# A change to a kernel

A Trainium2 kernel in Tile. Each change is traced through the code before it is run; then its result is given, and at the end why.

## The inputs

From the reference program:

~~~python
D_MODEL = 1024
BATCH = 1
SEQ = 512
DEPTH = 1
CHUNK = 64
Q_BLOCK = 128
PLE_DIM = 256
D_MIX = D_MODEL
D_ATTN = D_MIX // 2
D_CONV = D_MIX - D_ATTN
N_HEADS_A = 4
HEAD_DIM_V = D_ATTN // N_HEADS_A
HEAD_DIM_QK = HEAD_DIM_V // 2
CONV_WIDTH = 3
N_IN_PARTS = 8
D_IN = 4 * D_ATTN + 4 * D_CONV
EPS = 1e-6
SUBLN_EPS = 1e-5
DEPTH_2 = 2
N_A_LAYERS = DEPTH_2 // 2
N_B_LAYERS = DEPTH_2 - N_A_LAYERS
CHUNK_2 = 128
A_WIDTH = 2 * D_MODEL
A_GROUPS = 8
A_GROUP_CH = A_WIDTH // A_GROUPS
HEAD_DIM = 64
N_Q_HEADS = D_MODEL // HEAD_DIM
N_KV_HEADS = 4
Q_PER_KV = N_Q_HEADS // N_KV_HEADS
B_WIDTH = N_Q_HEADS * HEAD_DIM
KV_WIDTH = N_KV_HEADS * HEAD_DIM
WINDOW = 128
BLOCK = 128
_drawn_inputs = setup_inputs
def setup_inputs(seed=0):
    out = dict(first_inputs(seed))
    for name, value in second_inputs(seed + 1).items():
        if name != "x":
            out[name + "_2"] = value
    return out
def setup_inputs(seed=0):
    import zlib
    import numpy as np
    out = dict(_drawn_inputs(seed))
    spreads = {}
    factors = {'lambda_k1': 2.773,
     'lambda_q2': 2.922,
     'subln_gain': 13.305,
     'post_norm_gain': 8.912,
     'ple_norm_gain': 17.183,
     'a_ln_g_2': 17.826,
     'a_ln_b_2': 42.163,
     'a_b_s_2': 4.994,
     'a_pre_g_2': 2.682,
     'a_post_g_2': 4.545,
     'kv_norm_g_2': 3.906,
     'b_sinks_2': 30.096,
     'b_pre_g_2': 4.098,
     'b_post_g_2': 17.644}
    for name, (base, spread) in spreads.items():
        noise = np.random.default_rng([zlib.crc32(name.encode()), seed]).standard_normal(out[name].shape)
        drawn = base * np.exp(spread * noise) if base else spread * noise
        out[name] = __import__('jax').numpy.asarray(drawn.astype(out[name].dtype))
    for name, factor in factors.items():
        out[name] = (out[name] * factor).astype(out[name].dtype)
    return out
~~~

## The kernel

This version passes the check below.

~~~python
import heapq
import math
from contextlib import ExitStack
import concourse.bass as bass
import concourse.tile as tile
from concourse import mybir
from concourse.masks import make_identity
from concourse._compat import with_exitstack
F32 = mybir.dt.float32
F32R = mybir.dt.float32r
AF = mybir.ActivationFunctionType
ALU = mybir.AluOpType
AX = mybir.AxisListType
PSUM = bass.MemoryType.PSUM
P = 128
T = 512
NT = T // P
KD = 8
EPS = 1e-6
SUBLN_EPS = 1e-5
NEG = -1e30
RING = 81
WRAW = 3
WHL = 3
AHEAD_RAW = 5
AHEAD_HL = 2
LAG_S = 2
F_HALF = 6
POOL_NORM = True
POOL_RES = ()
HB_AT = 7
POOL_ST6 = False
DENSE_B = (0, 1, 2, 3, 4, 5, 6, 7, 8, 9, 10, 11, 12, 13, 14, 15)
ORDER_B = tuple((pr, b) for pr in range(2) for b in range(4))
AHEAD_END = 1
H_START = 8000
LAM_AT = 40000
WIDE = ('an', 'n1', 'n3', 'n4', 'n6')
LAT = 130.0
KLATE = 3
BANKS = 7
PACE_A, PACE_B, PACE_LN, PACE_H = 4500, 3500, 8000, 7000
WARM = 10
V_PRE, V_POST, V_PLE, V_APRE, V_APOST, V_KV, V_BPRE = (8 * i for i in range(7))
V_LNG, V_LNB = 56, 72
V_SUB = 88
V_CONV = 89
NVEC = 101
H_NSL, H_ISL, H_QSC = 0, 16, 32
NCST = 40
HALF = (slice(0, 256), slice(256, 512))
SLOPE_A = [2.0 ** (-8 * (h + 1) / 4) for h in range(4)]
SLOPE_B = [2.0 ** (-8.0 * (h + 1) / 16) for h in range(16)]
R_SINK = 0
R_LAM = 16
NROW = 16 + 256
KEPT = [("a_w_out", i) for i in range(8 + 2 * (F_HALF - 4), 16)] + [("w_kv", i) for i in range(4)]
SEQ = (
    [("w_in", i) for i in (0, 1, 2, 3, 4, 5, 8, 9, 10, 11, 6, 7, 12, 13, 14, 15)]
    + [("w_in", 16 + 4 * part + h) for h in range(4) for part in range(4)]
    + [("w_out", i) for i in range(8)]
    + [("w_ple", i) for i in range(2)]
    + [("w_gate", i) for i in range(8)]
    + [("a_w_in", i) for i in range(16)]
    + [("a_w_in", 16 + 16 * z + f) for f in range(16) for z in range(2)]
    + [("a_w_out", i) for i in range(16)]
    + [("w_kv", i) for i in range(4)]
    + [("b_w_in", i) for i in DENSE_B]
    + [("b_w_out", i) for i in (*range(8), *range(8))]
)
KEPT = {i for i, w in enumerate(SEQ) if w in KEPT} | set(range(len(SEQ) - 2, len(SEQ)))
class Flow:
    def __init__(self):
        self.eng = dict(pe=0.0, dve=0.0, act=0.0, pool=0.0, dma=0.0, sp=0.0)
        self.ready = {}
        self.heap, self.conds = [], []
        self.seq = 0
    @property
    def t(self):
        return self.eng["pe"]
    def at(self, aps):
        return max((self.ready.get(a.tensor.name, 0.0) + LAT for a in aps), default=0.0)
    def op(self, engine, cost, out, ins, after=0.0):
        end = max(self.eng[engine], self.at(ins), after) + cost
        self.eng[engine] = end
        for o in out:
            self.ready[o.tensor.name] = end
    def spawn(self, gen):
        self.seq += 1
        self._step(gen, self.seq)
    def _step(self, gen, seq):
        try:
            w = next(gen)
        except StopIteration:
            return
        if callable(w):
            self.conds.append((w, seq, gen))
        else:
            at = self.t + w if isinstance(w, (int, float)) else self.at(w)
            heapq.heappush(self.heap, (at, seq, gen))
    def _poll(self):
        again = True
        while again:
            again = False
            for c in list(self.conds):
                if c[0]():
                    self.conds.remove(c)
                    self._step(c[2], c[1])
                    again = True
    def tick(self):
        while self.heap and self.heap[0][0] <= self.t:
            _, seq, gen = heapq.heappop(self.heap)
            self._step(gen, seq)
        self._poll()
    def until(self, cond):
        self._poll()
        while not cond():
            at, seq, gen = heapq.heappop(self.heap)
            self.eng["pe"] = max(self.t, at)
            self._step(gen, seq)
            self._poll()
    def drain(self):
        self.until(lambda: not self.heap and not self.conds)
@with_exitstack
def block(ctx: ExitStack, tc: tile.TileContext, xT, pT, w_in, w_out, w_ple, w_gate, a_w_in, a_w_out,
          w_kv, b_w_in, b_w_out, vecs, rows, bs_rows, gp_rows, csts, w_sT, tri, tabA, tabB, out):
    nc = tc.nc
    drams = dict(w_in=w_in, w_out=w_out, w_ple=w_ple, w_gate=w_gate, a_w_in=a_w_in, a_w_out=a_w_out,
                 w_kv=w_kv, b_w_in=b_w_in, b_w_out=b_w_out)
    const = ctx.enter_context(tc.tile_pool(name="const", bufs=1))
    ring = ctx.enter_context(tc.tile_pool(name="ring", bufs=RING))
    wraw = ctx.enter_context(tc.tile_pool(name="wraw", bufs=WRAW))
    whl = ctx.enter_context(tc.tile_pool(name="whl", bufs=WHL))
    small = ctx.enter_context(tc.tile_pool(name="small", bufs=6))
    psum = ctx.enter_context(tc.tile_pool(name="psum", bufs=8, space=PSUM))
    F = Flow()
    uid = [0]
    def nm(s):
        uid[0] += 1
        return f"{s}_{uid[0]}"
    def rt(name, dt=F32):
        return ring.tile([P, T], dt, tag="r", name=nm(name))
    def rt2(name):
        return rt(name + "h", F32R), rt(name + "l", F32R)
    live = [0]
    COUNTED = ("kv", "bsc", "btr", "bpv", "ht", "b_w_in")
    def pst(name):
        live[0] += name in COUNTED
        return psum.tile([P, T], F32, tag="ps", name=nm(name))
    def pfree(n=1):
        live[0] -= n
    def banks(n):
        return lambda: live[0] + n <= BANKS
    def sm(name, n):
        return small.tile([P, n], F32, tag=f"s{n}", name=nm(name))
    def size(a):
        return math.prod(a.shape[1:])
    def is_ap(*args):
        return [a for a in args if not isinstance(a, (int, float, type(None)))]
    def act(o, a, func, bias=0.0, scale=1.0, accum_out=None, after=0.0):
        nc.scalar.activation(o, a, func, bias=bias, scale=scale, accum_out=accum_out)
        ex = is_ap(bias, scale, accum_out)
        F.op("act", 80 + 0.84 * size(o) + 93 * len(ex), [o] + is_ap(accum_out), [a] + is_ap(bias, scale), after)
    def stt(o, a, sc, b, op0, op1):
        nc.vector.scalar_tensor_tensor(o, a, sc, b, op0, op1)
        F.op("dve", 70 + 1.04 * size(o) + 65 * len(is_ap(sc)), [o], [a, b] + is_ap(sc))
    def tt(o, a, b, op, after=0.0):
        nc.vector.tensor_tensor(o, a, b, op)
        F.op("dve", 70 + 1.04 * size(o), [o], [a, b], after)
    def ptt(o, a, b, op):
        nc.gpsimd.tensor_tensor(o, a, b, op)
        F.op("pool", 350 + 260 * size(o) if op == ALU.pow else 100 + 2.4 * size(o), [o], [a, b])
    def ts(o, a, s0, s1, op0, op1=None):
        if op1 is None:
            nc.vector.tensor_scalar(o, a, s0, None, op0)
        else:
            nc.vector.tensor_scalar(o, a, s0, s1, op0, op1)
        F.op("dve", 70 + 0.8 * size(o), [o], [a] + is_ap(s0, s1))
    def addmax(o, a, b, s0, mx):
        nc.vector.tensor_tensor_reduce(o, a, b, 1.0, s0, ALU.add, ALU.max, mx)
        F.op("dve", 90 + 1.04 * size(o), [o, mx], [a, b] + is_ap(s0))
    def recip(o, a):
        nc.vector.reciprocal(o, a)
        F.op("dve", 70 + 8 * size(o), [o], [a])
    def vcopy(o, a):
        nc.vector.tensor_copy(o, a)
        F.op("dve", 70 + 0.8 * size(o), [o], [a])
    def dma(q, o, a, kb=256):
        q.dma_start(o, a)
        F.eng["dma"] = max(F.eng["dma"], F.t) + kb * 2.9
        F.ready[o.tensor.name] = F.eng["dma"] + 2000
    def mm(o, a, b, start, stop, cost=None):
        nc.tensor.matmul(o, a, b, start=start, stop=stop)
        F.op("pe", cost or max(107.0, 2 + b.shape[-1] / 2.4), [o], [a, b])
    def mm3(o, a, b, first, last):
        (ah, al), (bh, bl) = a, b
        mm(o, ah, bh, first, False)
        mm(o, ah, bl, False, False)
        mm(o, al, bh, False, last)
    def transpose(o, a):
        nc.tensor.transpose(o, a, ident)
        F.op("pe", 114, [o], [a])
    raws, hls, wpos = {}, {}, [0, 0, 0, 0]
    def wsplit(n):
        raw = raws.pop(n)
        t0 = F.t
        if n in KEPT:
            his, los = [[rt("wk", F32R) for _ in range(2)] for _ in range(2)]
        else:
            hi = whl.tile([P, 1024], F32R, tag="hi", name=nm("whi"))
            lo = whl.tile([P, 1024], F32R, tag="lo", name=nm("wlo"))
            his, los = [[w[:, :512], w[:, 512:]] for w in (hi, lo)]
        for c in range(2):
            r = raw[:, c * 512:(c + 1) * 512]
            act(his[c], r, AF.Copy, after=t0)
            yield [his[c]]
            if wpos[3] < n:
                yield lambda: wpos[3] >= n
            tt(los[c], r, his[c].bitcast(F32), ALU.subtract, after=t0)
        def part(a, n):
            return his[a // 512][:, a % 512:a % 512 + n], los[a // 512][:, a % 512:a % 512 + n]
        hls[n] = part
        wpos[3] = n + 1
        wload(wpos[2] - 1)
    def wload(cur):
        while wpos[0] < min(len(SEQ), cur + AHEAD_RAW + 1) and wpos[3] >= wpos[0] - WRAW + 1:
            name, i = SEQ[wpos[0]]
            raw = wraw.tile([P, 1024], F32, tag="raw", name=nm("raw"))
            raws[wpos[0]] = raw
            if wpos[0] < 3:
                for k in range(2):
                    c = slice(k * 512, k * 512 + 512)
                    dma(nc.sync, raw[:, c], drams[name][i][:, c])
                    dma(nc.sync, x[2 * wpos[0] + k], xT[2 * wpos[0] + k])
                if wpos[0] == 2:
                    for k in (6, 7):
                        dma(nc.sync, x[k], xT[k])
                    for o, a in ((row, rows), (tbA, tabA), (cst, csts), (tbB, tabB)):
                        dma(nc.sync, o, a)
            else:
                dma(nc.sync, raw, drams[name][i], 512)
            wpos[0] += 1
    def wfill(cur):
        wload(cur)
        while wpos[1] < min(len(SEQ), cur + AHEAD_HL + 1 + (AHEAD_END if cur >= len(SEQ) - 6 else 0)):
            wpos[1] += 1
            F.spawn(wsplit(wpos[1] - 1))
    def wget(name, i):
        cur = wpos[2]
        assert SEQ[cur] == (name, i), (SEQ[cur], name, i)
        wfill(cur)
        wpos[2] += 1
        need(hls, cur)
        return hls.pop(cur)
    def need(d, *keys):
        F.until(lambda: all(k in d for k in keys))
        return d[keys[0]]
    def hneed(d, k, half):
        if half is None:
            return need(d, k)
        a = need(d, (k, half))
        return [t[:, HALF[half]] for t in a]
    def fm(name, c0, acts, n=KD, half=None, ws=None):
        if name in COUNTED:
            F.until(lambda: live[0] < 8)
        o = pst(name)
        if half is not None:
            o = o[:, HALF[half]]
        for k in range(n):
            if k % 8 == 0:
                w = ws[k // 8] if ws else wget(name, c0 + k // 8)
            a = hneed(acts, k, half)
            mm3(o, w(k % 8 * P, P), a, k == 0, k == n - 1)
            F.tick()
        return o
    def ko(name, c0, acts, n=KD, half=None):
        os = [pst(name) for _ in range(4)]
        if half is not None:
            os = [o[:, HALF[half]] for o in os]
        for k in range(n):
            if k % 2 == 0:
                w = wget(name, c0 + k // 2)
            a = hneed(acts, k, half)
            for i, (p, q) in enumerate(((0, 0), (0, 1), (1, 0)) if k == 0 else ()):
                for f in range(4):
                    mm(os[f], w(f * P, P)[p], a[q], i == 0, False)
            for f in range(4):
                if k:
                    mm3(os[f], w(k % 2 * 512 + f * P, P), a, False, k == n - 1)
                F.tick()
        return os
    def tm(name, c0, acts):
        os = [pst(name) for _ in range(NT)]
        for k in range(KD):
            if k % 2 == 0:
                w = wget(name, c0 + k // 2)
            a = need(acts, k)
            for t in range(NT):
                q = slice(t * P, (t + 1) * P)
                mm3(os[t], (a[0][:, q], a[1][:, q]), w(k % 2 * 512, 512), k == 0, k == KD - 1)
                F.tick()
        return os
    def gsplit(src, d, key, name, gain=None, dst=None):
        hi, lo = dst or rt2(name)
        if gain is None:
            act(hi, src, AF.Copy)
        else:
            act(hi, src, AF.Copy, scale=gain)
        yield [hi]
        if gain is None:
            tt(lo, src, hi.bitcast(F32), ALU.subtract)
        else:
            stt(lo, src, gain, hi.bitcast(F32), ALU.mult, ALU.subtract)
        if d is not None:
            d[key] = (hi, lo)
    class Stat:
        def __init__(self, n=KD, add2=None):
            self.total = n
            self.add2 = add2 or tt
            self.acc, self.n = [None] * 2, [0] * 2
        def add(self, src, half=None):
            c, hs = (slice(0, T), (0, 1)) if half is None else (HALF[half], (half,))
            sq = rt("sq")
            act(sq[:, c], src if src.shape[-1] == c.stop - c.start else src[:, c], AF.Square)
            yield [sq]
            n = self.n[hs[0]]
            for h in hs:
                self.n[h] += 1
            if n == 0:
                for h in hs:
                    self.acc[h] = sq
            else:
                a = self.acc[hs[0]]
                self.add2(a[:, c], a[:, c], sq[:, c], ALU.add)
    def cols(accs, n, eps, half=None):
        ts_ = range(NT) if half is None else (2 * half, 2 * half + 1)
        o = pst("st")
        for t in ts_:
            mm(o[:, t:t + 1], accs[t // 2][:, t * P:(t + 1) * P], ones, True, True, 214)
        var = sm("var", NT)
        c = slice(ts_[0], ts_[-1] + 1)
        ts(var[:, c], o[:, c], 1.0 / n, eps, ALU.mult, ALU.add)
        r = small.tile([P, NT], F32, tag="rstd", name=nm("rstd"), bufs=4)
        ptt(r[:, c], var[:, c], mhalf[:, c], ALU.pow)
        return r
    def bcast(r, half=None):
        o = pst("bc")
        for t in range(NT) if half is None else (2 * half, 2 * half + 1):
            mm(o[:, t * P:(t + 1) * P], r[:, t:t + 1].to_broadcast([P, P]), ident, True, True, 224)
        return o
    def bcast_wide(r, out):
        rh = small.tile([P, NT], F32R, tag="rh", name=nm("rh"), bufs=2)
        rl = small.tile([P, NT], F32R, tag="rl", name=nm("rl"), bufs=2)
        vcopy(rh, r)
        tt(rl, r, rh.bitcast(F32), ALU.subtract)
        ds = rt2("dg")
        for d, h in zip(ds, (rh, rl)):
            v = d.rearrange("p (t c) -> p t c", c=P)
            ptt(v, ident.unsqueeze(1).to_broadcast([P, NT, P]), h.bitcast(F32).unsqueeze(2).to_broadcast([P, NT, P]),
                ALU.mult)
        yield list(ds)
        o = pst("bc")
        mm(o, onesr, ds[0], True, False)
        mm(o, onesr, ds[1], False, True)
        out.append(o)
    def norm(stat, d, name, n=1024, eps=EPS, copy=True, half=None):
        key = name if half is None else (name, half)
        yield lambda: all(stat.n[h] == stat.total for h in ((0, 1) if half is None else (half,)))
        yield stat.acc if half is None else [stat.acc[half]]
        r = cols(stat.acc, n, eps, half)
        d[name + "c" if half is None else (name + "c", half)] = r
        yield [r]
        if name in WIDE:
            os = []
            yield from bcast_wide(r, os)
            o = os[0]
        else:
            o = bcast(r, half)
        if copy:
            rb = rt(name + "rb")
            act(rb, o, AF.Copy)
            d[key] = rb
        else:
            d[key] = o
    D = {}
    x = [rt("x") for _ in range(KD)]
    vec = const.tile([P, NVEC], F32, name="vec")
    nc.sync.dma_start(vec, vecs)
    row = const.tile([P, NROW], F32, name="row")
    cst = const.tile([P, NCST], F32, name="cst")
    tbA = const.tile([P, T], F32, name="tbA")
    tbB = const.tile([P, 256], F32, name="tbB")
    ident = const.tile([P, P], F32, name="ident")
    make_identity(nc, ident)
    ones = const.tile([P, 1], F32, name="ones")
    nc.vector.memset(ones, 1.0)
    onesq = const.tile([P, P], F32, name="onesq")
    nc.vector.memset(onesq, 1.0)
    onesr = const.tile([P, P], F32R, name="onesr")
    nc.vector.tensor_copy(onesr, onesq)
    mhalf = const.tile([P, 16], F32, name="mhalf")
    nc.vector.memset(mhalf, -0.5)
    def v1(base, j):
        return vec[:, base + j:base + j + 1]
    def half_silu2(ps, rb, name, d, key):
        z = rt(name)
        tt(z, ps, rb, ALU.mult)
        if name == "bz":
            pfree()
        th = rt(name + "t")
        act(th, z, AF.Tanh, scale=0.5)
        yield [th]
        o = rt(name + "s")
        stt(o, th, 1.0, z, ALU.add, ALU.mult)
        d[key] = o
    h1 = {}
    wload(0)
    warm = pst("warm")
    for _ in range(WARM):
        nc.tensor.matmul(warm[:, :P], onesq, onesq, start=True, stop=True)
    st = Stat()
    def first_stat(k):
        yield 1500 * k
        yield from st.add(x[k])
    w = None
    for k in range(KD):
        if k < 2 * WHL:
            if k % 2 == 0:
                w = wsplit(k // 2)
                next(w)
                wpos[1] += 1
        hi, lo = rt2("h1")
        act(hi, x[k], AF.Copy, scale=v1(V_PRE, k))
        if k < 2 * WHL:
            next(w, None)
        stt(lo, x[k], v1(V_PRE, k), hi.bitcast(F32), ALU.mult, ALU.subtract)
        h1[k] = hi, lo
    for k in range(KD):
        F.spawn(first_stat(k))
    F.spawn(norm(st, D, "n1"))
    lambda_init = 0.8 - 0.6 * math.exp(-0.3 * 0)
    nlam = const.tile([P, 1], F32, name="nlam")
    gsub = const.tile([P, 1], F32, name="gsub")
    hg = const.tile([P, KD], F32, name="hg")
    def lam():
        yield LAM_AT
        pr = small.tile([P, 64], F32, tag="lampr", name="lampr", bufs=1)
        ls = sm("ls", 2)
        for i in range(2):
            c = R_LAM + 128 * i
            tt(pr, row[:, c:c + 64], row[:, c + 64:c + 128], ALU.mult)
            nc.vector.tensor_reduce(ls[:, i:i + 1], pr, AX.X, ALU.add)
        le = sm("le", 2)
        act(le, ls, AF.Exp)
        yield [le]
        tt(nlam, le[:, 1:2], le[:, 0:1], ALU.subtract)
        ts(nlam, nlam, lambda_init, None, ALU.subtract)
        ts(gsub, vec[:, V_SUB:V_SUB + 1], 0.5 * (1.0 - lambda_init), None, ALU.mult)
        ts(hg, vec[:, V_PLE:V_PLE + KD], 0.5, None, ALU.mult)
        D["lam"] = True
    F.spawn(lam())
    Q, K, V = {}, {}, {}
    LO, HI = slice(0, 64), slice(64, 128)
    def move(o, a):
        nc.sync.dma_start(o.bitcast(F32), a.bitcast(F32))
        F.eng["dma"] = max(F.eng["dma"], F.t) + 128 * 2.9
        F.eng["sp"] = max(F.eng["sp"], F.at([a]), F.t) + 560
        F.ready[o.tensor.name] = F.eng["sp"] + 2000
    def ev_q2(o, scale, rb, d, key):
        yield lambda: rb in D
        f = rt("ev")
        stt(f, o, scale, D[rb], ALU.mult, ALU.mult)
        pfree()
        got = {}
        yield from gsplit(f, got, 0, "q")
        h, l = got[0]
        yield [l]
        s1 = rt("qs", F32R)
        move(s1[HI], h[HI])
        move(s1[LO], l[HI])
        yield [s1]
        move(h[HI], l[LO])
        d[key] = [h, s1]
    def ev_k2(o, rb, d, key):
        yield lambda: rb in D
        f = rt("ev")
        tt(f, o, D[rb], ALU.mult)
        pfree()
        got = {}
        yield from gsplit(f, got, 0, "k")
        yield [got[0][1]]
        if key == 1:
            yield lambda: KLATE in QB
        second = [rt("kh", F32R), rt("kl", F32R)]
        for a, k in zip(got[0], second):
            move(k[LO], a[HI])
            move(k[HI], a[HI])
        yield second
        for a in got[0]:
            move(a[HI], a[LO])
        d[key] = [list(got[0]), second]
    def ev_q(o, scale, rb, d, key):
        yield lambda: rb in D
        f = rt("ev")
        stt(f, o, scale, D[rb], ALU.mult, ALU.mult)
        st = [rt("qs", F32R) for _ in range(2)]
        act(st[0][LO], f[LO], AF.Copy)
        act(st[1][HI], f[HI], AF.Copy)
        yield st
        tt(st[0][HI], f[LO], st[0][LO].bitcast(F32), ALU.subtract)
        tt(st[1][LO], f[HI], st[1][HI].bitcast(F32), ALU.subtract)
        d[key] = st
    def ev_k(o, rb, d, key):
        yield lambda: rb in D
        f = rt("ev")
        tt(f, o, D[rb], ALU.mult)
        got = []
        for a, b in ((LO, HI), (HI, LO)):
            kh = rt("kh", F32R)
            act(kh[a], f[a], AF.Copy)
            vcopy(kh[b], f[a])
            got.append([kh])
        yield [got[0][0], got[1][0]]
        for i, (a, b) in enumerate(((LO, HI), (HI, LO))):
            kl = rt("kl", F32R)
            for c in (a, b):
                tt(kl[c], f[a], got[i][0][a].bitcast(F32), ALU.subtract)
            got[i].append(kl)
        d[key] = got
    def scores(o, q, k):
        mm(o, q, k[0], True, False)
        mm(o, q, k[1], False, True)
    def ev_rows(o, t, d, key):
        f = rt("ev")
        ts(f, o, D["n1c"][:, t:t + 1], None, ALU.mult)
        yield from gsplit(f, d, key, "v")
    A, MIX, SZA, done = {}, {}, {}, [0] * 4
    def attn_unit(h, b):
        kk = (b + 1) * P
        qs = slice(b * P, (b + 1) * P)
        nmx = sm("nmx", 2)
        ssum = sm("ssum", 2)
        es = []
        for m in range(2):
            o = pst("sc")
            scores(o[:, :kk], Q[h][m][:, qs], [a[:, :kk] for a in K[h][m]])
            es.append(o)
        yield es
        for m in range(2):
            o = es[m]
            es[m] = rt("s")
            addmax(es[m][:, :kk], o[:, :kk], tbA[:, T - kk:], -3e38, nmx[:, m:m + 1])
        neg = sm("neg", 2)
        ts(neg, nmx, -SLOPE_A[h], None, ALU.mult)
        for m in range(2):
            act(es[m][:, :kk], es[m][:, :kk], AF.Exp, bias=neg[:, m:m + 1], scale=SLOPE_A[h],
                accum_out=ssum[:, m:m + 1])
        yield es
        yield lambda: "lam" in D
        rs = sm("rs", 2)
        recip(rs, ssum)
        tt(rs[:, 1:2], rs[:, 1:2], nlam, ALU.mult)
        ts(es[0][:, :kk], es[0][:, :kk], rs[:, 0:1], None, ALU.mult)
        stt(es[0][:, :kk], es[1][:, :kk], rs[:, 1:2], es[0][:, :kk], ALU.mult, ALU.add)
        yield [es[0]]
        if (h, 0) not in A:
            for j in range(NT):
                A[h, j] = rt2("pt")
        o = pst("tr")
        for j in range(b + 1):
            js = slice(j * P, (j + 1) * P)
            transpose(o[:, js], es[0][:, js])
        for j in range(b + 1):
            act(A[h, j][0][:, qs], o[:, j * P:(j + 1) * P], AF.Copy)
        yield [A[h, b][0]]
        for j in range(b + 1):
            tt(A[h, j][1][:, qs], o[:, j * P:(j + 1) * P], A[h, j][0][:, qs].bitcast(F32), ALU.subtract)
        done[h] += 1
        if done[h] == NT:
            yield [A[h, NT - 1][1]]
            yield from attn_pv(h)
    def attn_pv(h):
        yield lambda: all(j in V for j in range(NT))
        yield [a for j in range(NT) for a in V[j]]
        o = pst("pv")
        d = slice(h * P, (h + 1) * P)
        for j in range(NT):
            c = slice(j * P, T)
            ph, pl = A.pop((h, j))
            mm3(o[:, c], [a[:, d] for a in V[j]], (ph[:, c], pl[:, c]), j == 0, j == NT - 1)
        yield [o]
        sq = rt("asq")
        act(sq, o, AF.Square)
        yield [sq]
        r = cols([sq, sq], P, SUBLN_EPS)
        yield [r]
        if "an" in WIDE:
            os = []
            yield from bcast_wide(r, os)
            bc = os[0]
        else:
            bc = bcast(r)
        rb = rt("anrb")
        act(rb, bc, AF.Copy)
        yield [rb]
        at = rt("at")
        stt(at, o, gsub, rb, ALU.mult, ALU.mult)
        yield lambda: h in SZA
        tt(at, at, SZA[h], ALU.mult)
        yield [at]
        yield from gsplit(at, MIX, 3 + h, "ya")
    def attn_master():
        for h in range(4):
            yield lambda: h in Q and h in K
            yield [K[h][1][1], Q[h][1]]
            for b in range(NT):
                F.spawn(attn_unit(h, b))
                yield PACE_A
    C = {}
    def ev_mul(o, rb, key):
        f = rt(key[0])
        tt(f, o, rb, ALU.mult)
        C[key] = f
        return
        yield
    def conv(h, o, rb):
        uf = rt("uf")
        tt(uf, o, rb, ALU.mult)
        g = rt("g")
        ptt(g, C.pop(("c", h)), uf, ALU.mult)
        yield [g]
        cv = rt("cv")
        act(cv, g, AF.Copy, scale=v1(V_CONV, 8 + h))
        yield [cv]
        for i in (1, 2):
            stt(cv[:, i:], g[:, :T - i], v1(V_CONV, 8 - 4 * i + h), cv[:, i:], ALU.mult, ALU.add)
        yield lambda: ("b", h) in C
        b = C.pop(("b", h))
        tt(cv, cv, b, ALU.mult)
        yield lambda: ("z", h) in C
        tt(cv, cv, C.pop(("z", h)), ALU.mult)
        yield [cv]
        yield from gsplit(cv, MIX, h if h < 3 else 7, "yc")
    def ev_b(o, rb, key):
        f = rt("b")
        stt(f, o, 0.5, rb, ALU.mult, ALU.mult)
        C[key] = f
        return
        yield
    os = ko("w_in", 0, h1)
    for h in range(4):
        F.spawn(ev_q(os[h], 64 ** -0.5 / SLOPE_A[h], "n1", Q, h))
    F.spawn(attn_master())
    for h in range(2):
        F.spawn(ev_k(fm("w_in", 4 + h, h1), "n1", K, h))
    for t, o in enumerate(tm("w_in", 8, h1)):
        F.spawn(ev_rows(o, t, V, t))
    for h in range(2, 4):
        F.spawn(ev_k(fm("w_in", 4 + h, h1), "n1", K, h))
    rb1 = need(D, "n1")
    for h in range(4):
        F.spawn(half_silu2(fm("w_in", 12 + h, h1), rb1, "za", SZA, h))
    for h in range(4):
        F.spawn(half_silu2(fm("w_in", 16 + h, h1), rb1, "zc", C, ("z", h)))
        F.spawn(ev_b(fm("w_in", 20 + h, h1), rb1, ("b", h)))
        F.spawn(ev_mul(fm("w_in", 24 + h, h1), rb1, ("c", h)))
        F.spawn(conv(h, fm("w_in", 28 + h, h1), rb1))
    def ev_out(o, ys, st, base, f, half=None):
        c = slice(0, T) if half is None else HALF[half]
        if f not in ys:
            ys[f] = rt("y")
        sq = st.add(o, half)
        w = next(sq)
        act(ys[f][:, c], o, AF.Copy, scale=v1(base, f))
        yield w
        yield from sq
    def residual(res, ys, key, xs, sp, gain, half=None):
        dk = key if half is None else (key, half)
        c = slice(0, T) if half is None else HALF[half]
        yield lambda: dk in D
        yield [D[dk]]
        rb = D[dk][:, c]
        prev = None
        tt(ys[0][:, c], ys[0][:, c], rb, ALU.mult)
        for f in range(KD):
            y = ys[f]
            if f + 1 < KD:
                tt(ys[f + 1][:, c], ys[f + 1][:, c], rb, ALU.mult)
            if f not in xs:
                xs[f] = y
                sp["t", f] = rt2("res")
            o = y
            (ptt if f in POOL_RES else tt)(o[:, c], y[:, c], res[f][:, c], ALU.add)
            hi, lo = sp["t", f]
            act(hi[:, c], o[:, c], AF.Copy, scale=1.0 if gain is None else v1(gain, f))
            if prev is not None:
                res_lo(*prev)
            prev = (o[:, c], hi[:, c], lo[:, c], gain, f, sp, half)
            yield [y]
        yield [prev[1]]
        res_lo(*prev)
    def res_lo(o, hi, lo, gain, f, sp, half):
        if gain is None:
            tt(lo, o, hi.bitcast(F32), ALU.subtract)
        else:
            stt(lo, o, v1(gain, f), hi.bitcast(F32), ALU.mult, ALU.subtract)
        sp[f if half is None else (f, half)] = sp["t", f]
    xr = [rt("xr") for _ in range(KD)]
    for k in range(KD):
        dma(nc.sync, xr[k], xT[k])
    PP = {}
    for k in range(2):
        t = rt("p")
        dma(nc.sync, t, pT[k])
        F.spawn(gsplit(t, PP, k, "p"))
    st, ys = Stat(), {}
    for f, o in enumerate(ko("w_out", 0, MIX)):
        F.spawn(ev_out(o, ys, st, V_POST, f))
    for f in range(4, 8):
        F.spawn(ev_out(fm("w_out", f, MIX), ys, st, V_POST, f))
    F.spawn(norm(st, D, "n2", copy=False))
    X2, G2, E = {}, {}, {}
    F.spawn(residual(xr, ys, "n2", X2, G2, None))
    st_e = Stat()
    def ev_e(o, f):
        e = rt("e")
        act(e, o, AF.Copy)
        E["raw", f] = e
        yield lambda: all(k in G2 for k in range(KD))
        yield 700 * f
        yield from st_e.add(e)
    def e_norm():
        yield from norm(st_e, D, "n3")
        for f in range(KD):
            e = E.pop(("raw", f))
            stt(e, e, hg[:, f:f + 1], D["n3"], ALU.mult, ALU.mult)
            E[f] = e
            yield [e]
    for c in range(2):
        w = wget("w_ple", c)
        for i in range(4):
            o = pst("e")
            for k in range(2):
                mm3(o, w((i * 2 + k) * P, P), need(PP, k), k == 0, k == 1)
                F.tick()
            F.spawn(ev_e(o, c * 4 + i))
    F.spawn(e_norm())
    X3, H2 = {}, {}
    st4 = Stat()
    def ev_gate(o, f):
        th = rt("th")
        act(th, o, AF.Tanh, scale=0.5)
        yield [th]
        yield lambda: f in E
        stt(th, th, 1.0, E.pop(f), ALU.add, ALU.mult)
        y = rt("x3")
        tt(y, th, X2.pop(f), ALU.add)
        X3[f] = y
        yield [y]
        yield from gsplit(y, H2, f, "h2", v1(V_APRE, f))
        yield from st4.add(y)
    for f, o in enumerate(ko("w_gate", 0, G2)):
        F.spawn(ev_gate(o, f))
    for f in range(4, 8):
        F.spawn(ev_gate(fm("w_gate", f, G2), f))
    F.spawn(norm(st4, D, "n4"))
    VR, VN, BN, S = {}, {}, {}, {}
    def ev_gv(o, t, c):
        yield lambda: "n4c" in D
        f = rt("gv")
        act(f, o, AF.Gelu_apprx_tanh, scale=D["n4c"][:, t:t + 1])
        VR[t, c] = f
        yield [f]
        if c == 0:
            BN[t] = small.tile([P, 4, 6], F32, tag="bns", name=nm("bns"), bufs=4)
        nc.vector.bn_stats(BN[t][:, c], f)
        F.op("dve", 600, [BN[t]], [f])
        if c == 3:
            mv = small.tile([P, 2], F32, tag="mv", name=nm("mv"), bufs=4)
            nc.vector.bn_aggr(mv, BN[t])
            F.op("dve", 100, [mv], [BN[t]])
            var = sm("lnv", 1)
            ts(var, mv[:, 1:2], EPS, None, ALU.add)
            r = small.tile([P, 1], F32, tag="lnr", name=nm("lnr"), bufs=4)
            ptt(r, var, mhalf[:, :1], ALU.pow)
            BN["mv", t] = (mv, r)
    def ln(c):
        for t in range(NT):
            yield lambda: ("mv", t) in BN
            mv, r = BN["mv", t]
            f = VR.pop((t, c))
            ts(f, f, mv[:, 0:1], r, ALU.subtract, ALU.mult)
            F.spawn(gsplit(f, VN, (t, c), "vn"))
            yield [f]
    def ln_all():
        for c in range(4):
            yield from ln(c)
            yield PACE_LN
    def spatial_weights():
        wst = [rt("wst"), rt("wst")]
        trit = const.tile([P, P], F32, name="trit")
        dma(nc.sync, trit, tri, 64)
        for i in range(2):
            dma(nc.sync, wst[i], w_sT[i])
        yield wst
        for i in range(2):
            v = wst[i].rearrange("p (g t) -> p g t", t=P)
            tt(v, v, trit.unsqueeze(1).to_broadcast([P, 4, P]), ALU.mult)
        for i in range(4):
            w = rt("ws", F32R)
            v = w.rearrange("p (g s t) -> p g s t", s=2, t=P)
            src = wst[i // 2][:, i % 2 * 256:i % 2 * 256 + 256].rearrange("p (g t) -> p g t", t=P)
            yield [wst[i // 2]]
            yield from gsplit(src, None, None, "ws", None, (v[:, :, 0], v[:, :, 1]))
            S["w", i] = w
        yield [S["w", i] for i in range(4)]
        yield 4000
        for i in range(2):
            o = pst("rs")
            for j in range(2):
                v = S["w", 2 * i + j].rearrange("p (g s t) -> p g s t", s=2, t=P)
                for q in range(2):
                    mm(o[:, HALF[j]].rearrange("p (g t) -> p g t", t=P), onesr, v[:, :, q], q == 0, q == 1)
            b = rt("bs")
            dma(nc.sync, b, bs_rows[i])
            rs = rt("rs")
            yield [o]
            act(rs, o, AF.Copy)
            S["rs", i], S["bs", i] = rs, b
    F.spawn(spatial_weights())
    for c in range(4):
        for t, o in enumerate(tm("a_w_in", 4 * c, H2)):
            F.spawn(ev_gv(o, t, c))
    F.spawn(ln_all())
    rb4 = need(D, "n4")
    Y2, UZ = {}, {}
    def ev_u(o, f):
        u = rt("gu")
        tt(u, o, rb4, ALU.mult)
        act(u, u, AF.Gelu_apprx_tanh)
        UZ["u", f] = u
        return
        yield
    def ev_z(o, f):
        yield from half_silu2(o, rb4, "gz", UZ, ("z", f))
        u = UZ.pop(("u", f))
        stt(u, u, 0.5, UZ.pop(("z", f)), ALU.mult, ALU.mult)
        UZ[f] = u
    def spatial(f):
        g, c = f // 2, f // 4
        cs = slice((f % 4) * P, (f % 4 + 1) * P)
        gs = slice((g % 4) * P, (g % 4 + 1) * P)
        for t in range(NT):
            need(VN, (t, c))
        need(S, ("w", g // 2), ("rs", g // 4))
        w = S["w", g // 2][:, g % 2 * 256:g % 2 * 256 + 256]
        os = [pst("sp") for _ in range(2)]
        for t in range(NT):
            o = os[t // 2][:, HALF[t % 2]]
            mm(o, VN[t, c][0][:, cs], w, True, False)
            mm(o, VN[t, c][1][:, cs], w, False, True)
            F.tick()
        F.spawn(ev_sp(os, f, g, gs))
    def ev_sp(os, f, g, gs):
        b2 = small.tile([P, P], F32, tag="b2", name=nm("b2"), bufs=2)
        stt(b2, S["rs", g // 4][:, gs], v1(V_LNB, f), S["bs", g // 4][:, gs], ALU.mult, ALU.add)
        s = rt("sp")
        yield [os[0]]
        for i in range(2):
            sv = s[:, HALF[i]].rearrange("p (n t) -> p n t", t=P)
            ov = os[i].rearrange("p (n s t) -> p n s t", s=2, t=P)
            stt(sv, ov[:, :, 1], v1(V_LNG, f), b2.unsqueeze(1).to_broadcast([P, 2, P]), ALU.mult, ALU.add)
            stt(sv, ov[:, :, 0], v1(V_LNG, f), sv, ALU.mult, ALU.add)
        yield lambda: f in UZ
        tt(s, s, UZ.pop(f), ALU.mult)
        yield [s]
        yield from gsplit(s, Y2, f, "y2")
    for f in range(16):
        F.spawn(ev_u(fm("a_w_in", 16 + f, H2), f))
        F.spawn(ev_z(fm("a_w_in", 32 + f, H2), f))
        if f >= LAG_S:
            spatial(f - LAG_S)
    for f in range(16 - LAG_S, 16):
        spatial(f)
    st, ys = Stat(), {}
    for f, o in enumerate(ko("a_w_out", 0, Y2, 16)):
        F.spawn(ev_out(o, ys, st, V_APOST, f))
    HH, HK, HB = {}, {}, {}
    YH = {}
    for k in range(16):
        need(Y2, k)
        YH[k, 0] = YH[k, 1] = Y2[k]
    for f in range(4, F_HALF):
        F.spawn(ev_out(fm("a_w_out", 8 + 2 * (f - 4), Y2, 16), ys, st, V_APOST, f))
    ws = {}
    for half in range(2):
        for f in range(F_HALF, 8):
            for i in range(2):
                if half == 0:
                    ws[f, i] = wget("a_w_out", 8 + 2 * (f - 4) + i)
            F.spawn(ev_out(fm("a_w_out", 0, YH, 16, half, [ws[f, 0], ws[f, 1]]), ys, st, V_APOST, f, half))
        F.spawn(norm(st, D, "n5", copy=False, half=half))
        F.spawn(residual(X3, ys, "n5", HH, HK, V_KV, half))
    st6 = Stat(add2=ptt if POOL_ST6 else None)
    def h_b():
        for f in range(KD):
            yield lambda: (HB_AT, 1) in HK and (f, 1) in HK
            F.spawn(gsplit(HH[f], HB, f, "hb", v1(V_BPRE, f)))
        yield lambda: all(f in HB for f in range(KD))
        for f in range(KD):
            F.spawn(st6.add(HH[f]))
    F.spawn(h_b())
    ok = [pst("kv") for _ in range(4)]
    for half in range(2):
        hs = HALF[half]
        for k in range(KD):
            if k % 2 == 0 and half == 0:
                ws[k // 2] = wget("w_kv", k // 2)
            w = ws[k // 2]
            a = hneed(HK, k, half)
            c = k % 2 * 512
            for i in range(2):
                mm3(ok[i][:, hs], w(c + i * P, P), a, k == 0, k == KD - 1)
                F.tick()
            for t in range(2):
                q = slice(t * P, (t + 1) * P)
                mm3(ok[2 + t][:, hs], (a[0][:, q], a[1][:, q]), w(c + 256, 256), k == 0, k == KD - 1)
                F.tick()
    F.spawn(norm(st6, D, "n6"))
    KS, VZ, QB, SZB, YB, TB = {}, {}, {}, {}, {}, {}
    def ev_v(o, t):
        yield lambda: "n6" in D
        f = rt("vf")
        ts(f[:, :256], o, D["n6c"][:, t:t + 1], None, ALU.mult)
        if t > 1:
            pfree()
        v = rt("vz", F32R)
        fv = f[:, :256].rearrange("p (a s d) -> p a s d", s=2, d=64)
        def half(lo):
            w = v.rearrange("p (a q d) -> p a q d", a=2, d=64)
            return w[:, :, 1:3] if lo else w[:, :, 0::3]
        act(half(0), fv, AF.Copy)
        yield [v]
        tt(half(1), fv, half(0).bitcast(F32), ALU.subtract)
        VZ[t] = v
    for i in range(2):
        F.spawn(ev_k2(ok[i], "n6", KS, i))
    for t in range(NT):
        F.spawn(ev_v(ok[2 + t % 2][:, HALF[t // 2]], t))
    sinkp = const.tile([P, 16], F32, name="sinkp")
    tt(sinkp, row[:, R_SINK:R_SINK + 16], cst[:, H_ISL:H_ISL + 16], ALU.mult)
    PO = {}
    def swa_unit(pr, b, s):
        nb = 1 if b == 0 else 2
        kw = nb * P
        ksl = slice((b + 1) * P - kw, (b + 1) * P)
        bq = slice(b * P, (b + 1) * P)
        h0 = 8 * pr + 4 * s
        mx = sm("bmx", 4)
        sums = sm("bsum", 4)
        yield banks(2)
        os = [pst("bsc"), pst("bsc")]
        oo = [os[i // 2][:, (i % 2) * 256:(i % 2) * 256 + kw] for i in range(4)]
        for i in range(4):
            scores(oo[i], QB[4 * pr + i][s][:, bq], [a[:, ksl] for a in KS[pr][s]])
        yield os
        es = [rt("be"), rt("be")]
        ev = [es[i // 2][:, (i % 2) * 256:(i % 2) * 256 + kw] for i in range(4)]
        for i in range(4):
            addmax(ev[i], oo[i], tbB[:, 256 - kw:], sinkp[:, h0 + i:h0 + i + 1], mx[:, i:i + 1])
        pfree(2)
        neg = sm("bneg", 4)
        tt(neg, mx, cst[:, H_NSL + h0:H_NSL + h0 + 4], ALU.mult)
        for i in range(4):
            act(ev[i], ev[i], AF.Exp, bias=neg[:, i:i + 1], scale=SLOPE_B[h0 + i], accum_out=sums[:, i:i + 1])
        dn = sm("bdn", 4)
        tt(dn, neg, row[:, R_SINK + h0:R_SINK + h0 + 4], ALU.add)
        act(dn, dn, AF.Exp)
        yield [dn]
        tt(dn, dn, sums, ALU.add)
        rd = sm("brd", 4)
        recip(rd, dn)
        for i in range(4):
            if i < 2:
                nc.gpsimd.tensor_scalar(ev[i], ev[i], rd[:, i:i + 1], None, ALU.mult)
                F.op("pool", 450 + 2.37 * size(ev[i]), [ev[i]], [ev[i], rd])
        yield [rd]
        for i in range(2, 4):
            act(ev[i], ev[i], AF.Copy, scale=rd[:, i:i + 1])
        yield es
        hd = 2 * pr + s
        pts = []
        for kb in range(nb):
            yield banks(1)
            o = pst("btr")
            for i in range(4):
                transpose(o[:, i * P:(i + 1) * P], ev[i][:, kb * P:(kb + 1) * P])
            pts.append({})
            yield from gsplit(o, pts[-1], 0, "bp")
            pfree()
        yield [a for p in pts for a in p[0]]
        yield lambda: all(b - nb + 1 + kb in VZ for kb in range(nb))
        yield banks(1)
        o = pst("bpv")
        for kb in range(nb):
            v = VZ[b - nb + 1 + kb][:, hd * P:(hd + 1) * P]
            for j in range(2):
                mm(o, v, pts[kb][0][j], kb == j == 0, kb == nb - 1 and j == 1)
        own, other = (LO, HI) if s == 0 else (HI, LO)
        yield [o]
        c = rt("pc")
        act(c[own], o[other], AF.Copy)
        yield [c]
        if (pr, b) not in PO:
            PO[pr, b] = [rt("y4"), 0]
        y = PO[pr, b][0]
        tt(y[own], o[own], c[own], ALU.add)
        pfree()
        PO[pr, b][1] += 1
        if PO[pr, b][1] == 2:
            yield lambda: all(4 * pr + i in SZB for i in range(4))
            yield [y, SZB[4 * pr + 3]]
            for i in range(4):
                yi = y[:, i * P:(i + 1) * P]
                stt(yi, yi, 0.5, SZB[4 * pr + i][:, bq], ALU.mult, ALU.mult)
            got = {}
            yield from gsplit(y, got, 0, "yb")
            for i in range(4):
                YB[4 * pr + i, b] = [a[:, i * P:(i + 1) * P] for a in got[0]]
    def swa_master():
        for pr, b in ORDER_B:
            yield lambda: pr in KS and all(4 * pr + i in QB for i in range(4))
            yield [q for i in range(4) for q in QB[4 * pr + i]] + [k for ks in KS[pr] for k in ks]
            for s in range(2):
                F.spawn(swa_unit(pr, b, s))
                yield PACE_B
    gpost = [rt("gp") for _ in range(2)]
    for j in range(2):
        dma(nc.sync, gpost[j], gp_rows[j])
    HT = {}
    def h_tokens():
        yield H_START
        for t in range(NT):
            for j in range(2):
                yield PACE_H
                yield banks(1)
                o = pst("ht")
                for f in range(4):
                    transpose(o[:, f * P:(f + 1) * P], HH[4 * j + f][:, t * P:(t + 1) * P])
                HT[t, j] = rt("ht")
                yield [o]
                act(HT[t, j], o, AF.Copy)
                pfree()
    F.spawn(swa_master())
    for n, i in enumerate(DENSE_B):
        if n == 8:
            F.spawn(h_tokens())
        o = fm("b_w_in", i, HB)
        if i < 8:
            F.spawn(ev_q2(o, cst[:, H_QSC + i:H_QSC + i + 1], "n6", QB, i))
        else:
            F.spawn(half_silu2(o, need(D, "n6"), "bz", SZB, i - 8))
    Y, SS = {}, {}
    def ev_last(o, t, j):
        if t not in SS:
            SS[t] = sm("ss", 2)
        sq, y = rt("sq"), rt("y")
        act(sq, o, AF.Square, accum_out=SS[t][:, j:j + 1])
        Y[t, j] = y
        if j == 0:
            tt(y, o, gpost[j], ALU.mult)
            yield [SS[t]]
            ts(SS[t][:, :1], SS[t][:, :1], 1.0 / 1024, EPS, ALU.mult, ALU.add)
            return
        var = sm("var1", 1)
        stt(var, SS[t][:, 1:], 1.0 / 1024, SS[t][:, :1], ALU.mult, ALU.add)
        r = small.tile([P, 1], F32, tag="rstd1", name=nm("rstd"), bufs=4)
        ptt(r, var, mhalf[:, :1], ALU.pow)
        tt(y, o, gpost[j], ALU.mult)
        yield [r]
        for j in (1, 0):
            stt(Y[t, j], Y[t, j], r, HT[t, j], ALU.mult, ALU.add)
            nc.sync.dma_start(out[t][:, j * 512:j * 512 + 512], Y[t, j])
    def last(o, t, k, w):
        mm3(o, need(YB, (k, t)), w(k % 2 * 512, 512), k == 0, k == KD - 1)
        F.tick()
    for half in range(2):
        for j in range(2):
            os = [pst("b_w_out") for _ in range(2)]
            ws = []
            for k in range(KD):
                if k % 2 == 0:
                    ws.append(wget("b_w_out", 4 * j + k // 2))
                for t in range(2 if not half or not j or k < 4 else 1):
                    last(os[t], 2 * half + t, k, ws[k // 2])
            F.spawn(ev_last(os[0], 2 * half, j))
            if half and j:
                for k in range(4, KD):
                    last(os[1], 3, k, ws[k // 2])
            F.spawn(ev_last(os[1], 2 * half + 1, j))
    F.drain()
_ORDER = ["xT", "pT", "w_in", "w_out", "w_ple", "w_gate", "a_w_in", "a_w_out", "w_kv", "b_w_in", "b_w_out",
          "vecs", "rows", "bs_rows", "gp_rows", "csts", "w_sT", "tri", "tabA", "tabB"]
def _layout(i):
    import numpy as np
    def fm(w):
        k, f = w.shape
        return w.reshape(k // 1024, 8, P, f // P, P).transpose(3, 0, 2, 1, 4).reshape(-1, P, 1024)
    def tm(w):
        k, f = w.shape
        return w.reshape(k // 256, 2, P, f // 512, 512).transpose(3, 0, 2, 1, 4).reshape(-1, P, 1024)
    def half(w):
        return np.concatenate([tm(w[:, :512]), fm(w[:, 512:])])
    a = {}
    a["xT"] = i["x"][0].T.reshape(8, P, T)
    a["pT"] = i["p"][0, 0].T.reshape(2, P, T)
    w = i["w_in"][0]
    q, k, v, za, b, c, u, zc = (w[:, 512 * j:512 * j + 512] for j in range(8))
    a["w_in"] = np.concatenate([tm(q), fm(k), tm(v), fm(za), fm(zc), fm(b), fm(c), fm(u)])
    a["w_out"] = half(i["w_out"][0].reshape(8, P, 1024)[[4, 5, 6, 0, 1, 2, 3, 7]].reshape(1024, 1024))
    w = i["w_ple_proj"][0]
    a["w_ple"] = w.reshape(2, P, 2, 4, P).transpose(2, 1, 3, 0, 4).reshape(2, P, 1024)
    a["w_gate"] = half(i["w_ple_gate"][0])
    w = i["a_w_in_2"][0]
    a["a_w_in"] = np.concatenate([tm(w[:, 2048:4096]), fm(w[:, :2048]), fm(w[:, 4096:])])
    a["a_w_out"] = half(i["a_w_out_2"][0])
    a["w_kv"] = tm(np.concatenate([i["w_k_2"], i["w_v_2"]], axis=1))
    heads = [8 * p + 4 * s + j for p in range(2) for j in range(4) for s in range(2)]
    cols = np.concatenate([np.arange(64 * h, 64 * h + 64) for h in heads])
    w = i["b_w_in_2"][0]
    a["b_w_in"] = np.concatenate([fm(w[:, :1024][:, cols]), fm(w[:, 1024:][:, cols])])
    w = i["b_w_out_2"][0][cols]
    a["b_w_out"] = tm(w)
    feat = [i[n].reshape(-1, P).T for n in ("pre_norm_gain", "post_norm_gain", "ple_norm_gain", "a_pre_g_2",
                                            "a_post_g_2", "kv_norm_g_2", "b_pre_g_2",
                                            "a_ln_g_2", "a_ln_b_2", "subln_gain", "conv_w")]
    a["vecs"] = np.concatenate(feat, axis=1)
    lam = [i[n].reshape(-1) for n in ("lambda_q1", "lambda_k1", "lambda_q2", "lambda_k2")]
    r = np.concatenate([i["b_sinks_2"].reshape(-1)] + lam)
    a["rows"] = np.broadcast_to(r, (P, NROW))
    a["bs_rows"] = np.broadcast_to(i["a_b_s_2"].reshape(2, 1, 512), (2, P, 512))
    a["gp_rows"] = np.broadcast_to(i["b_post_g_2"].reshape(2, 1, 512), (2, P, 512))
    a["w_sT"] = i["a_w_s_2"][0].transpose(2, 0, 1).reshape(P, 2, 512).transpose(1, 0, 2)
    f32 = np.float32
    s, t = np.arange(P)[:, None], np.arange(P)[None]
    a["tri"] = (t >= s).astype(f32)
    r, c = np.arange(P)[:, None], np.arange(T)[None]
    d = np.abs(r - (c - 384)).astype(f32)
    ok = (c - 384) // 64 <= r // 64
    a["tabA"] = np.where(ok, -d, f32(NEG)).astype(f32)
    c = np.arange(256)[None]
    d = (128 + r - c).astype(f32)
    a["tabB"] = np.where((d >= 0) & (d < 128), -d, f32(NEG)).astype(f32)
    sl = np.array(SLOPE_B, f32)
    qsc = np.array([[64 ** -0.5 / SLOPE_B[8 * (t // 4) + 4 * (p // 64) + t % 4] for t in range(8)] for p in range(P)])
    a["csts"] = np.concatenate([np.tile(-sl, (P, 1)), np.tile((1 / sl.astype(np.float64)), (P, 1)), qsc], axis=1).astype(f32)
    return {n: np.ascontiguousarray(a[n]) for n in _ORDER}
def build(shapes):
    import concourse.bacc as bacc
    nc = bacc.Bacc("TRN2", target_bir_lowering=False, num_devices=1)
    args = [nc.dram_tensor(f"in_{n}", shapes[n], F32, kind="ExternalInput").ap() for n in _ORDER]
    o = nc.dram_tensor("out_0", (NT, P, 1024), F32, kind="ExternalOutput").ap()
    with tile.TileContext(nc) as tc, tc.manual_schedule():
        block(tc, *args, o)
    return nc
def kernel(**inputs):
    import numpy as np
    from concourse.bass_utils import run_bass_kernel_spmd
    a = _layout({n: np.asarray(v) for n, v in inputs.items()})
    nc = build({n: v.shape for n, v in a.items()})
    r = run_bass_kernel_spmd(nc, [{f"in_{n}": v for n, v in a.items()}], core_ids=[0])
    got = np.asarray(r.results[0]["out_0"])
    return got.reshape(1, T, 1024)
~~~

## The check

Each version is built for the chip and then run in the instruction-level simulator with its race detector on. The run must end, and the outputs must be finite and agree with the reference within bounds. A version can fail by a data race, a semaphore race, a deadlock, NaN or inf, wrong values, a read of memory that it has not written, or a refusal by the build. The simulator fills memory that was never written with NaN and refuses most reads of bytes that still belong to an earlier tile. Tile gives a tile its slot at its first write; tiles of one tag take their slots in the order in which the code first writes them, while other ready work may be reordered; a deadlock over slots is found when the kernel is built.

## Change 1, to the kernel above

~~~diff
--- before.py
+++ after.py
@@ -143,7 +143,7 @@
     def rt2(name):
         return rt(name + "h", F32R), rt(name + "l", F32R)
     live = [0]
-    COUNTED = ("kv", "bsc", "btr", "bpv", "ht", "b_w_in")
+    COUNTED = ("kv", "bsc", "btr", "bpv", "ht", "b_w_in", "b_w_out")
     def pst(name):
         live[0] += name in COUNTED
         return psum.tile([P, T], F32, tag="ps", name=nm(name))
@@ -152,7 +152,7 @@
     def banks(n):
         return lambda: live[0] + n <= BANKS
     def sm(name, n):
-        return small.tile([P, n], F32, tag=f"s{n}", name=nm(name))
+        return small.tile([P, n], F32, tag=f"s{n}", name=nm(name), bufs=40 if n == NT else 6)
     def size(a):
         return math.prod(a.shape[1:])
     def is_ap(*args):
@@ -388,7 +388,7 @@
     nc.sync.dma_start(vec, vecs)
     row = const.tile([P, NROW], F32, name="row")
     cst = const.tile([P, NCST], F32, name="cst")
-    tbA = const.tile([P, T], F32, name="tbA")
+    tbA = rt("tbA")
     tbB = const.tile([P, 256], F32, name="tbB")
     ident = const.tile([P, P], F32, name="ident")
     make_identity(nc, ident)
@@ -465,7 +465,7 @@
         nc.sync.dma_start(o.bitcast(F32), a.bitcast(F32))
         F.eng["dma"] = max(F.eng["dma"], F.t) + 128 * 2.9
         F.eng["sp"] = max(F.eng["sp"], F.at([a]), F.t) + 560
-        F.ready[o.tensor.name] = F.eng["sp"] + 2000
+        F.ready[o.tensor.name] = F.eng["sp"] + 3000
     def ev_q2(o, scale, rb, d, key):
         yield lambda: rb in D
         f = rt("ev")
@@ -1034,9 +1034,6 @@
             for s in range(2):
                 F.spawn(swa_unit(pr, b, s))
                 yield PACE_B
-    gpost = [rt("gp") for _ in range(2)]
-    for j in range(2):
-        dma(nc.sync, gpost[j], gp_rows[j])
     HT = {}
     def h_tokens():
         yield H_START
@@ -1047,19 +1044,21 @@
                 o = pst("ht")
                 for f in range(4):
                     transpose(o[:, f * P:(f + 1) * P], HH[4 * j + f][:, t * P:(t + 1) * P])
-                HT[t, j] = rt("ht")
+                h = rt("ht")
                 yield [o]
-                act(HT[t, j], o, AF.Copy)
+                act(h, o, AF.Copy)
+                HT[t, j] = h
                 pfree()
     F.spawn(swa_master())
     for n, i in enumerate(DENSE_B):
-        if n == 8:
-            F.spawn(h_tokens())
         o = fm("b_w_in", i, HB)
         if i < 8:
             F.spawn(ev_q2(o, cst[:, H_QSC + i:H_QSC + i + 1], "n6", QB, i))
         else:
             F.spawn(half_silu2(o, need(D, "n6"), "bz", SZB, i - 8))
+    gpost = [rt("gp") for _ in range(2)]
+    for j in range(2):
+        dma(nc.sync, gpost[j], gp_rows[j])
     Y, SS = {}, {}
     def ev_last(o, t, j):
         if t not in SS:
@@ -1069,6 +1068,7 @@
         Y[t, j] = y
         if j == 0:
             tt(y, o, gpost[j], ALU.mult)
+            pfree()
             yield [SS[t]]
             ts(SS[t][:, :1], SS[t][:, :1], 1.0 / 1024, EPS, ALU.mult, ALU.add)
             return
@@ -1077,15 +1077,19 @@
         r = small.tile([P, 1], F32, tag="rstd1", name=nm("rstd"), bufs=4)
         ptt(r, var, mhalf[:, :1], ALU.pow)
         tt(y, o, gpost[j], ALU.mult)
+        pfree()
         yield [r]
+        yield lambda: (t, 0) in HT and (t, 1) in HT
         for j in (1, 0):
             stt(Y[t, j], Y[t, j], r, HT[t, j], ALU.mult, ALU.add)
             nc.sync.dma_start(out[t][:, j * 512:j * 512 + 512], Y[t, j])
     def last(o, t, k, w):
         mm3(o, need(YB, (k, t)), w(k % 2 * 512, 512), k == 0, k == KD - 1)
         F.tick()
+    F.spawn(h_tokens())
     for half in range(2):
         for j in range(2):
+            F.until(lambda: live[0] <= 6)
             os = [pst("b_w_out") for _ in range(2)]
             ws = []
             for k in range(KD):
~~~

### Trace

1. The hunks in order.
 - `COUNTED` gains `"b_w_out"`: the build-time count `live` of PSUM tiles (tag `ps`, 8 banks).
 - `sm` passes `bufs=40 if n == NT else 6`: tag `s4` goes from 6 to 40 slots.
 - `tbA` moves from `const` to the ring tag `r` (81 slots of 2048 bytes).
 - `move` uses `+ 3000`: planner time of the half-partition DMAs.
 - `gpost` and its two DMAs move behind the `b_w_in` loop.
 - `h_tokens` binds `HT[t, j]` after the copy; its spawn moves to just before the output loop.
 - `ev_last` gains `pfree()` in both branches and a wait on `HT`.
 - The output loop gains `F.until(lambda: live[0] <= 6)`.

2. Space, in bytes per partition. Ring 81*2048 = 165888, `wraw` 3*4096 = 12288, `whl` 6*4096 = 24576: 202752. Constants before the change, padded to 32: vec 416, row 1088, cst 160, tbA 2048, tbB 1024, ident 512, ones 32, onesq 512, onesr 512, mhalf 64, nlam 32, gsub 32, hg 32, trit 512, sinkp 64: 7040. Small: s4, s2, s1 at 192 each, rstd 128, rh 64, rl 64, lampr 256, bns 384, mv 128, lnr 128, b2 1024, rstd1 128: 2880. The old sum is 212672. The Trainium skill's SBUF page gives about 208 KiB usable, 212992. The change takes 2048 away and adds 34*32 = 1088, giving 211712. It fits with about 1,100 to spare.

3. Are the slot counts of one tag consistent? `sm` is called with n of 1, 2 and 4 only; `s4` always gets 40, `s2` and `s1` always 6, the pool's own default. No tag sees two values.

4. `tbA` in the ring. Who writes it before `addmax(..., tbA[:, T - kk:], ...)`? `wload(0)` runs with `wpos[3] = 0`, so it loads weights 0, 1 and 2; at `wpos[0] == 2` it issues the DMA of all 512 columns. The shape is [128, 512] F32 both times. `rt` is defined above the new line, and the tile's name is unique through `nm`. The tile is written whole, ahead of every attention unit.

5. Does one more long-lived ring tile exceed 81? It lives from the first loads to the last `addmax` of head 3. At K3: `h1` 16, `Q` 8, `K` 16, `V` 8, `rb1` 1, `tbA` 1 is 50 even with no head retired; `A` of two heads adds 16 and `es` about 6, giving 72. By planner time, a `fm` of 8 `mm3` costs about 5.2 us, so `w_in` spans about 165 us; attention units start after about 30 us at 4.5 us each, 72 us for 16. By the last head most of `Q` and `K` are gone: `h1` 16, `V` 8, `Q` and `K` 6, `A` 8 to 16, `es` 6, `MIX` about 10, conv and gate tiles about 10, `ds` and rows 4: at most about 76. The estimate is not exact, but stays below 81.

6. The crowded later phase has `VN` 32, `H2` 16, `X3` 8 and the `VR` tiles. Does `tbA` reach it? `ko("w_out", 0, MIX)` needs every `MIX` key, so all four heads' `addmax` are emitted before it ends, and the gate phase follows. `tbA` has had its last reader by then and releases its slot. The `xr` loads come after the `w_in` loop, past the planned end of attention as well.

7. `move` with `+ 3000`: `F.ready` only decides when the planner resumes a generator. The real waits come from Tile's tracking of accesses to `h` and `s1`, which this line does not touch.

8. PSUM accounting. Every `pst("b_w_out")` adds one; is one taken off for each? `ev_last` runs up to its first yield inside `F.spawn`. For j = 0: `act`, `tt`, `pfree()`, then `yield [SS[t]]`. For j = 1: `act`, `stt`, `ptt`, `tt`, `pfree()`, then `yield [r]`. Both readers of `o` are emitted before the `pfree`. Four passes add 8 and take 8 off.

9. Can `F.until(lambda: live[0] <= 6)` or `need(YB, ...)` empty the heap? First pass: `live` holds only `bsc`, `btr`, `bpv` tiles whose generators sit in the heap on a timed yield, since `bz` frees at once and `n6` is known, so `live` falls. Two output tiles then leave `live` at 2 when units finish, so `banks(2)` (live <= 5) and `banks(1)` (live <= 6) are met. No unit holds a counted tile while it waits for banks: `pfree(2)` precedes `banks(1)`, and `btr` is freed in its own trip. Middle pass, half 0, j = 1: the earlier two are already freed. Last pass: in half 1, j = 1, `os[0]` is freed before `os[1]` finishes. The greatest count is 6 + 2 = 8, the number of banks, and every uncounted tile has its readers emitted earlier. No cycle.

10. `HT`. In the new code `h` is written by `act(h, o, AF.Copy)` before `HT[t, j] = h`. `ev_last` reads `HT[t, j]` for j 1 and 0 after `yield lambda: (t, 0) in HT and (t, 1) in HT`, so both writes precede the `stt`. With `H_START` 8000 and `PACE_H` 7000, t = 0 is ready around 22 us and t = 3 around 64 us, against about 41 us of output matmuls. Late ones are waited for: `F.drain()` continues until heap and conditions are empty, and `h_tokens` needs only `banks(1)`, with `live` 0 by then.

11. Does the wait pin too many slots? `rstd1` has 4 slots and four tiles (t 0..3). `ss` is used before the wait, so its two live tiles per half retire. Ring in the output phase: `HH` 8, `HT` up to 8, `Y` up to 8, `YB` 16, kept weights 8, `gpost` 2 is 50; early on `QB` 16, `KS` 8, `VZ` 4 and `SZB` 8 coexist, but then `YB`, `Y` and `HT` are partly empty. In the dense phase `HT` and `gpost` are gone, which lowers the load there.

12. `gpost` is bound and DMA'd before any `ev_last` is spawned; `tt(y, o, gpost[j], ALU.mult)` on VectorE has one PSUM input and one SBUF input, legal as before. `HH` is kept by its later transposes; its data is final before `HB` was split.

13. Weighing: the riskiest new access is the read of `HT[t, j]` by the final `stt` now that token transposes run late; the added lambda, with the binding after the copy, closes it. The residual doubt is the ring's peak with `tbA` inside, estimated under 81 rather than counted exactly. The forecast is a pass.

Verdict before the run: it passes the check (chance of passing: 85 in 100).

### Result

The version passed the check. It also gave the right result on a Trainium2 chip.

## Why change 1 passed

A near version deadlocked:

~~~text
DeadlockException: Deadlock detected!
Tile raw_1678_8004 (needed by I-8005, InstDMACopy from kernel.py::189) is waiting for a slot of tag 'raw' of pool 'wraw' (bufs=3); all of that tag's slots are held by raw_1531_7442, raw_1589_7659, raw_1638_7845.
Tile bdn_1648_7888 (needed by I-7889, InstTensorTensor from kernel.py::168) is waiting for a slot of tag 's4' of pool 'small' (bufs=6); all of that tag's slots are held by bdn_1612_7751, bdn_1633_7825, bneg_1647_7882, bsum_1601_7704, bsum_1624_7786, bsum_1641_7857.
[cut]
~~~

From that version to this one:

~~~diff
--- before.py
+++ after.py
@@ -153,5 +153,5 @@
         return lambda: live[0] + n <= BANKS
     def sm(name, n):
-        return small.tile([P, n], F32, tag=f"s{n}", name=nm(name))
+        return small.tile([P, n], F32, tag=f"s{n}", name=nm(name), bufs=40 if n == NT else 6)
     def size(a):
         return math.prod(a.shape[1:])
@@ -389,5 +389,5 @@
     row = const.tile([P, NROW], F32, name="row")
     cst = const.tile([P, NCST], F32, name="cst")
-    tbA = const.tile([P, T], F32, name="tbA")
+    tbA = rt("tbA")
     tbB = const.tile([P, 256], F32, name="tbB")
     ident = const.tile([P, P], F32, name="ident")
@@ -466,5 +466,5 @@
         F.eng["dma"] = max(F.eng["dma"], F.t) + 128 * 2.9
         F.eng["sp"] = max(F.eng["sp"], F.at([a]), F.t) + 560
-        F.ready[o.tensor.name] = F.eng["sp"] + 2000
+        F.ready[o.tensor.name] = F.eng["sp"] + 3000
     def ev_q2(o, scale, rb, d, key):
         yield lambda: rb in D
@@ -1035,7 +1035,4 @@
                 F.spawn(swa_unit(pr, b, s))
                 yield PACE_B
-    gpost = [rt("gp") for _ in range(2)]
-    for j in range(2):
-        dma(nc.sync, gpost[j], gp_rows[j])
     HT = {}
     def h_tokens():
@@ -1048,7 +1045,8 @@
                 for f in range(4):
                     transpose(o[:, f * P:(f + 1) * P], HH[4 * j + f][:, t * P:(t + 1) * P])
-                HT[t, j] = rt("ht")
+                h = rt("ht")
                 yield [o]
-                act(HT[t, j], o, AF.Copy)
+                act(h, o, AF.Copy)
+                HT[t, j] = h
                 pfree()
     F.spawn(swa_master())
@@ -1059,4 +1057,7 @@
         else:
             F.spawn(half_silu2(o, need(D, "n6"), "bz", SZB, i - 8))
+    gpost = [rt("gp") for _ in range(2)]
+    for j in range(2):
+        dma(nc.sync, gpost[j], gp_rows[j])
     Y, SS = {}, {}
     def ev_last(o, t, j):
~~~

The easiest place to break is tag `s4`. `swa_unit` draws `bmx`, `bsum`, `bneg`, `bdn` and `brd` from it. While a unit is paused at `yield [dn]`, `sums` and `dn` stay live, because `tt(dn, dn, sums, ALU.add)` and `recip(rd, dn)` come later in emission order.

The near message lists six holders: three `bsum`, two `bdn` and `bneg_1647_7882`. That is two paused units at 2 each, plus a third unit with `sums` and `neg`. The third unit's `bdn_1648` is the seventh tile. Its write, `tt(dn, neg, row[...])`, is a VectorE instruction. Likely the paused units' releasing VectorE instructions were emitted behind it, so no slot comes free. The `raw_1678` wait is likely downstream, since weight splits use the same engines; the message is cut, so the full cycle is not shown.

`bufs=40 if n == NT else 6` gives 40 slots. Even sixteen units paused there would hold 32, so 2+2+3 fits easily. The original kernel passed with 6 slots, so its emission order evidently kept fewer `s4` tiles live at once; planner timing, the bank counts and the `h_tokens` placement can all shift that order, and no run isolates which of them did. The rule (slot at first write, tag order as written) comes from the check.

Binding `HT[t, j] = h` after the copy also stops `ev_last` from emitting its read before the write; no run isolates this.

The trace in hindsight. The forecast was right. The deciding matter was missed, however: step 3 asks only whether "No tag sees two values" and never counts live `s4` tiles against 6 or 40. Step 2 uses the 34 extra slots only as bytes; its sums recount to 212672 and 211712. Step 7 rightly limits `+ 3000` to the planner, but did not follow emission order into slot pressure. Step 9 closes PSUM cycles, not those of `small`. Step 10 correctly closes the `HT` read, which step 13 ranks as riskiest. Step 5's peak of 76 and step 11's ring load were estimates; the pass settles that 81 slots suffice and that the space fits.

To carry over. When a change moves work in a generator-planned Tile kernel, count the live tiles of each small tag across units paused at a yield, at the write that needs the next slot, and compare with `bufs`.
